# A change to a kernel

A Trainium2 kernel in raw Bass. Each change is traced through the code before it is run; then its result is given, and at the end why.

## The inputs

From the reference program:

~~~python
D_MODEL = 1024
BATCH = 1
SEQ = 256
DEPTH = 2
DEC_BATCH = 8
DEC_SEQ = 16
PAST_LEN = 256
CHUNK = 64
N_HEADS = 16
HEAD_DIM = D_MODEL // N_HEADS
D_FF = 2816
CONV_K = 31
N_A = DEPTH // 2
N_B = DEPTH - N_A
N_SUB = 3
ALPHA = float((2 * DEPTH) ** 0.25)
BETA = float((8 * DEPTH) ** -0.25)
Q_BLOCK = 128
LN_EPS = 1e-5
kernel_name = 'yoco_conformer_fox_stream_step'
_drawn_inputs = setup_inputs
def setup_inputs(seed: int = 0) -> dict:
    key = jax.random.key(seed)
    ks = jax.random.split(key, 40)
    n = lambda i, shape, s: jax.random.normal(ks[i], shape, jnp.float32) * s
    D = D_MODEL
    return {
        'x_prompt': n(0, (BATCH, SEQ, D), 1.0),
        'x_sample': n(1, (DEC_BATCH, DEC_SEQ, D), 1.0),
        'cache_conv': n(2, (N_A, DEC_BATCH, CONV_K - 1, D), 0.5),
        'cache_k': n(3, (DEC_BATCH, PAST_LEN, N_HEADS, HEAD_DIM), 1.0),
        'cache_v': n(4, (DEC_BATCH, PAST_LEN, N_HEADS, HEAD_DIM), BETA),
        'cache_logf': jax.nn.log_sigmoid(3.0 + n(5, (DEC_BATCH, PAST_LEN, N_HEADS), 1.0)),
        'c_prompt': n(6, (BATCH, D), 1.0),
        'c_sample': n(7, (DEC_BATCH, D), 1.0),
        'w_ada': n(8, (DEPTH, D, N_SUB * 3 * D), 0.1 * D ** -0.5),
        'b_ada': n(9, (DEPTH, N_SUB * 3 * D), 0.01),
        'ln_g': 1.0 + n(10, (DEPTH, N_SUB, D), 0.01),
        'ln_b': n(11, (DEPTH, N_SUB, D), 0.01),
        'ffn_w_gate': n(12, (DEPTH, 2, D, D_FF), D ** -0.5),
        'ffn_w_up': n(13, (DEPTH, 2, D, D_FF), D ** -0.5),
        'ffn_w_down': n(14, (DEPTH, 2, D_FF, D), BETA * D_FF ** -0.5),
        'pw1_w': n(15, (N_A, D, 2 * D), D ** -0.5),
        'pw1_b': n(16, (N_A, 2 * D), 0.01),
        'dw_w': n(17, (N_A, CONV_K, D), CONV_K ** -0.5),
        'dw_b': n(18, (N_A, D), 0.01),
        'conv_ln_g': 1.0 + n(19, (N_A, D), 0.01),
        'conv_ln_b': n(20, (N_A, D), 0.01),
        'pw2_w': n(21, (N_A, D, D), BETA * D ** -0.5),
        'pw2_b': n(22, (N_A, D), 0.01),
        'w_ada_kv': n(23, (D, 2 * D), 0.1 * D ** -0.5),
        'b_ada_kv': n(24, (2 * D,), 0.01),
        'w_k': n(25, (D, D), D ** -0.5),
        'w_v': n(26, (D, D), BETA * D ** -0.5),
        'w_f': n(27, (D, N_HEADS), D ** -0.5),
        'b_f': jnp.linspace(1.0, 6.0, N_HEADS, dtype=jnp.float32) + n(28, (N_HEADS,), 0.01),
        'w_q': n(29, (N_B, D, D), D ** -0.5),
        'w_o': n(30, (N_B, D, D), BETA * D ** -0.5),
    }
def setup_inputs(seed=0):
    import zlib
    import numpy as np
    out = dict(_drawn_inputs(seed))
    spreads = {}
    factors = {'cache_logf': 8.0,
     'b_ada': 3.721,
     'pw1_b': 5.351,
     'dw_b': 8.0,
     'conv_ln_g': 8.0,
     'conv_ln_b': 8.0,
     'pw2_b': 7.823,
     'b_ada_kv': 3.964}
    for name, (base, spread) in spreads.items():
        noise = np.random.default_rng([zlib.crc32(name.encode()), seed]).standard_normal(out[name].shape)
        drawn = base * np.exp(spread * noise) if base else spread * noise
        out[name] = __import__('jax').numpy.asarray(drawn.astype(out[name].dtype))
    for name, factor in factors.items():
        out[name] = (out[name] * factor).astype(out[name].dtype)
    return out
~~~

## The kernel

This version passes the check below. Parts that the changes do not touch are left out, as marked.

~~~python
from contextlib import ExitStack
import numpy as np
import concourse.bass as bass
from concourse import mybir
F32 = mybir.dt.float32
F32R = mybir.dt.float32r
ALU = mybir.AluOpType
ACT = mybir.ActivationFunctionType
AX = mybir.AxisListType
P = 128
D = 1024
KT = D // P
SEQ = 256
DB, DS = 8, 16
T = SEQ + DB * DS
FF = 2816
FT = FF // P
PAST = 256
H, HD = 16, 64
# ... lines 20 to 22 left out
UROW = HIST + SEQ + DB * (HIST + DS)
UW = UROW + 2
UR = UROW - 2
NG = 1 + DB
# ... lines 27 to 29 left out
RING = 4
DOWN_K = ((0, 8), (8, 7), (15, 7))
FFN_UNITS = 2 * FT + 3 * KT
NK = PAST + DS
# ... lines 34 to 38 left out
U_K = U_FFN1 + FFN_UNITS
U_V = U_K + KT
U_FFN2 = U_V + KT
# ... lines 42 to 65 left out
C_ID, C_ONES, C_SEL9, C_SELH, C_MP, C_MS, C_ONE = 0, 128, 256, 265, 521, 649, 665
N_CONST = 793
def build_program(nc, W, ADA, par_d, con_d, x_d, c_d, conv_d, cw_d, kt_d, v_d, lf_d, wf_d,
                  y_o, kT_o, v_o, lf_o, conv_o, ncp_d, ncs_d):
    with ExitStack() as ctx:
        place = [(nc.sbuf_base + 31) // 32 * 32]
        def at(name, shape, offset, dt=F32):
            return nc.alloc_sbuf_tensor_at(name, shape, dt, offset=offset)
        def sb(name, shape, dt=F32):
            n = int(np.prod(shape[1:])) * 4
            o = place[0]
            place[0] += (n + 31) // 32 * 32
            return at(name, shape, o, dt)
        def sem(name):
            return ctx.enter_context(nc.semaphore(name))
        xa = sb("xa", [P, KT, T])
        z = sb("z", [P, KT, T])
        hH = sb("hH", [P, KT, T], F32R)
        hL = sb("hL", [P, KT, T], F32R)
        raw = sb("raw", [P, RING, UNIT])
        wH = sb("wH", [P, RING, UNIT], F32R)
        wL = sb("wL", [P, RING, UNIT], F32R)
        araw = sb("araw", [P, 2, 4, 256])
        hid = place[0]
        hidH = sb("hidH", [P, FT, T], F32R)
        hidL = sb("hidL", [P, FT, T], F32R)
        BLK = KT * T * 4
        land = at("land", [P, FIRST_CHUNKS, 2, 4, 256], hid)
        h32 = at("h32", [P, KT, T], hid + 3 * BLK)
        uF = at("uF", [P, KT, UW], hid)
        taps4 = at("taps4", [P, 2, QUADS, P], hid + 4 * KT * UW)
        conv_in = at("conv_in", [P, KT, DB, HIST], hid + 4 * BLK)
        u4 = at("u4", [P, 2, 4, UW], hid + 3 * BLK)
        conv_st = at("conv_st", [P, KT, HIST * NG], hid + 3 * BLK + 32 * UW)
        assert 4 * KT * UW + 8 * QUADS * P <= 3 * BLK
        assert 3 * BLK + 32 * UW + 4 * KT * HIST * NG <= 2 * FT * T * 4
        kvH = at("kvH", [P, KT, T], hid, F32R)
        kvL = at("kvL", [P, KT, T], hid + BLK, F32R)
        kv32 = at("kv32", [P, KT, T], hid + 2 * BLK)
        kF = at("kF", [P, KT, T], hid + 3 * BLK)
        vS = at("vS", [P, 3, D], hid + 4 * BLK)
# ... lines 107 to 112 stand in the diff
        lf_e = at("lf_e", [H, T], hL_off + 8 * T)
        lf_g = at("lf_g", [H, T], hL_off + 12 * T)
        lf_n = at("lf_n", [H, T], hL_off + 16 * T)
        q32 = at("q32", [P, KT, T], hid)
        o = hid + BLK
        qP = at("qP", [P, 2, 2, SEQ], o)
        VP = at("VP", [P, 2, 2, P], o + 4096)
        KP = at("KP", [P, 2, SEQ], o + 6144)
        knS = at("knS", [P, 2, KT, DS], o + 8192)
        Kn = at("Kn", [P, KT, DB * DS], o + 12288)
        KTb = at("KTb", [P, 2, KT, PAST], o + 16384)
        Vb = at("Vb", [P, 2, 2, D], o + 32768)
        o += 49152
        prS = at("prS", [P, 4, 512], hH_off)
        PT = at("PT", [P, 2, 512], hH_off + 8192)
        Vn = at("Vn", [DS, 2, D], hL_off)
        assert o <= hid + 2 * FT * T * 4
        par = sb("par", [P, N_PAR])
        con = sb("con", [P, N_CONST])
        mods = sb("mods", [P, KT * N_VEC, NG])
        craw = sb("craw", [P, KT, 32])
        cact = sb("cact", [P, KT, 32])
        wf = sb("wf", [P, KT, H])
        Am = sb("Am", [P, 2, KT, NG])
        Bm = sb("Bm", [P, 2, KT, NG])
        Gm = sb("Gm", [P, 2, KT, NG])
        gA = sb("gA", [P, 7 * KT])
        bA = sb("bA", [P, 7 * KT])
        sg = sb("sg", [P, 2, T])
        tmp = sb("tmp", [P, 2, T])
        epS = sb("epS", [P, 2, DB * DS])
        zs = sb("zs", [P, T])
        rstd = sb("rstd", [P, T])
        mS = sb("mS", [P, T])
        msq = sb("msq", [P, T])
        cS = sb("cS", [P, T])
# ... lines 149 to 162 stand in the diff
        bank = [ctx.enter_context(nc.psum_tensor(f"bank{i}", [P, 512], F32)) for i in range(8)]
        MEAN, VAR, ADB = bank[6], bank[4], bank[7]
        def pcol(name, c=0, n=1):
            a = PAR[name][0]
            return par[:, bass.ds(a + c, n)]
        par_in, wf_in, con_in, x_in, c_in, convc_in, lf_in, conv_out = (sem(n) for n in (
            "par_in", "wf_in", "con_in", "x_in", "c_in", "convc_in", "lf_in", "conv_out"))
        land_in = [sem(f"land_in{i}") for i in range(FIRST_CHUNKS)]
        w_in = [sem(f"w_in{i}") for i in range(RING)]
        w_hi = sem("w_hi")
        w_lo = sem("w_lo")
        w_used = sem("w_used")
        a_in = [sem(f"a_in{i}") for i in range(2)]
        a_mm, a_ev, a_tr, a_mod = (sem(n) for n in ("a_mm", "a_ev", "a_tr", "a_mod"))
        cact_ok, init_dve, init_pool = sem("cact_ok"), sem("init_dve"), sem("init_pool")
        z_ready = sem("z_ready")
        c_mm, cs_done, xc_done, xcp_done, y0_done = (sem(n) for n in (
            "c_mm", "cs_done", "xc_done", "xcp_done", "y0_done"))
        sq_done, sqs_done, ys_done, mean_ok, var_ok, msq_done = (sem(n) for n in (
            "sq_done", "sqs_done", "ys_done", "mean_ok", "var_ok", "msq_done"))
        ms_done, sd_done = sem("ms_done"), sem("sd_done")
        vr_done, rs_done, zc_done, zn_done = (sem(n) for n in (
            "vr_done", "rs_done", "zc_done", "zn_done"))
        ab0_done, ab_done, hp_done, hs1_done, hs_done, hh_done, hl_done, xa_done = (sem(n) for n in (
            "ab0_done", "ab_done", "hp_done", "hs1_done", "hs_done", "hh_done", "hl_done", "xa_done"))
        sm_done = sem("sm_done")
        gm_done = sem("gm_done")
        ep1_done = sem("ep1_done")
        sg_done = [sem(f"sg_done{i}") for i in range(4)]
        prod = [sem(f"prod{i}") for i in range(4)]
        hidh = [sem(f"hidh{i}") for i in range(4)]
        hidl = [sem(f"hidl{i}") for i in range(4)]
        hist_ok, sig_done, u_done, cv_mm, convst_ok = (sem(n) for n in (
            "hist_ok", "sig_done", "u_done", "cv_mm", "convst_ok"))
        taps_in = [sem(f"taps_in{i}") for i in range(2)]
        u4_in = [sem(f"u4_in{i}") for i in range(2)]
# ... lines 199 to 204 stand in the diff
        kp_in, vp_in, sk_in, sv_in = ([sem(f"{n}{i}") for i in range(2)] for n in ("kp_in", "vp_in", "sk_in", "sv_in"))
        om_done, o_mm = sem("om_done"), sem("o_mm")
        s_mm, nm_done, p_done, ri_done, pn_done, t_mm, pt_done, pv_mm, o_done = (sem(n) for n in (
            "s_mm", "nm_done", "p_done", "ri_done", "pn_done", "t_mm", "pt_done", "pv_mm", "o_done"))
        y_done = sem("y_done")
        GATE_VEC = [V_L0 + 2, V_L0 + 5, V_L0 + 8, V_L1 + 2, V_L1 + 5, V_L1 + 8]
# ... lines 211 to 220 left out
        def streams(ap):
            return ap.rearrange("p k (b t) -> p k b t", b=DB)
# ... lines 223 to 230 left out
        def width(kind, j):
            return P * (1 + j % 2) if kind == "p" else NK
        def window(ap, q):
            return (ap[:, q:q + SEQ],
                    ap[:, HIST + SEQ:UROW].rearrange("p (b t) -> p b t", b=DB)[:, :, q:q + DS])
        def over_tokens(ap, k):
            return ap.unsqueeze(3).to_broadcast([P, k, DB, DS])
# ... lines 238 to 243 left out
        def _(sp):
# ... lines 245 to 248 left out
            def w_units(n, count, wait=True):
                for j in range(count):
                    w_unit(n + j, j % RING, wait)
# ... lines 252 to 255 left out
            def ffn(fi):
                u, (c, na, nd) = FFN_U[fi], FFN_ADA[fi]
                if fi not in (0, 2):
                    w_units(u, RING)
                with sp.Fori(0, na) as i:
                    ada_chunk(c + i)
                    w_units(u + RING + RING * i, RING)
                if na < 11:
                    with sp.Fori(na, 11) as i:
                        w_units(u + RING + RING * i, RING)
                if nd:
                    with sp.Fori(0, 2) as i:
                        for dd in range(4):
                            ada_chunk(c + na + 4 * i + dd)
                            for j in range(3):
                                w_unit(u + 48 + 12 * i + 3 * dd + j, (3 * dd + j) % RING)
                else:
                    with sp.Fori(0, 5) as i:
                        w_units(u + 48 + RING * i, RING)
            sp.dma_start(craw[:], c_d).then_inc(c_in, 16)
            sp.dma_start(par[:], par_d).then_inc(par_in, 16)
            sp.dma_start(con[:], con_d).then_inc(con_in, 16)
            for p, c in enumerate(FIRST):
                for j in range(2):
                    sp.dma_start(land[:, c, j], ADA[2 * c + j]).then_inc(land_in[c], 16)
                if p == 1:
                    sp.dma_start(z[:], x_d).then_inc(x_in, 16)
                    w_units(U_FFN0, RING, wait=False)
            ffn(0)
            sp.dma_start(wf[:], wf_d).then_inc(wf_in, 16)
            sp.wait_ge(mean_ok, 1)
# ... lines 287 to 296 left out
            for i in range(4):
                w_units(U_PW1 + RING + RING * i, RING)
                for d in (2 * i - 1, 2 * i):
                    if d >= 0:
                        conv_tile(d)
            w_units(U_PW2 + RING, RING)
            conv_tile(KT - 1)
            sp.wait_ge(convst_ok, 1)
# ... lines 305 to 316 stand in the diff
            sp.dma_start(v_o.rearrange("(t p) n -> p t n", p=P), vS[:]).then_inc(kv_out, 16)
# ... lines 318 to 336 stand in the diff
            def next_k(b, s):
                sp.wait_ge(s_mm, JP + 2 * b - 2)
                stream_k(b, s)
            def next_v(b, s):
                sp.wait_ge(pv_mm, JP + 2 * b - 2)
                stream_v(b, s)
# ... lines 343 to 346 left out
            w_units(U_O, RING)
# ... lines 348 to 370 left out
            w_units(U_O + RING, RING)
# ... lines 372 to 378 left out
        def _(pool):
            g = nc.gpsimd
            g.memset(qbd[:], 0.0).then_inc(init_pool, 1)
            def center(n, q):
# ... lines 383 to 385 left out
                if q == 0:
                    g.tensor_tensor(z[:, 0, :], z[:, 0, :], cS[:], ALU.subtract).then_inc(y0_done, 1)
                else:
                    ks = slice(2 * q, 2 * q + 2)
                    g.tensor_tensor(xa[:, ks, :], xa[:, ks, :], cS[:].unsqueeze(1).to_broadcast([P, 2, T]),
                                    ALU.subtract).then_inc(xcp_done, 1)
            def add_tile(n, k):
                pool.wait_ge(z_ready, 2 + KT * n + k + 1)
                if k == 2:
                    g.tensor_tensor(zs[:], z[:, 1, :], z[:, 2, :], ALU.add).then_inc(ys_done, 1)
                elif k > 2:
                    pool.wait_ge(ys_done, 5 * n + k - 2)
                    g.tensor_tensor(zs[:], zs[:], z[:, k, :], ALU.add).then_inc(ys_done, 1)
            def add_square(n, k):
                pool.wait_ge(sq_done, KT * n + k + 1)
                if k == 1:
                    g.tensor_tensor(sqs[:], sqb[:, 0], sqb[:, 1], ALU.add).then_inc(sqs_done, 1)
                else:
                    pool.wait_ge(sqs_done, 6 * n + k - 1)
                    g.tensor_tensor(sqs[:], sqs[:], sqb[:, k % 2], ALU.add).then_inc(sqs_done, 1)
# ... lines 406 to 411 left out
            def modulate(mi):
# ... lines 413 to 416 left out
                for k0, nk in PARTS:
# ... lines 418 to 425 left out
                    g.tensor_tensor(dd, streams(z[:, ks, SEQ:T]),
                                    over_tokens(Am[:, mi % 2, ks, 1:NG], nk), ALU.mult).then_inc(hs1_done, nk)
                    pool.wait_ge(hs1_done, KT * mi + k0 + nk)
                    g.tensor_tensor(dd, dd, over_tokens(Bm[:, mi % 2, ks, 1:NG], nk), ALU.add)\
# ... lines 430 to 442 left out
            for k in range(KT):
                op = g.tensor_copy(uF[:, k, HIST + SEQ:UROW].rearrange("p (b t) -> p b t", b=DB)[:, :, 0:HIST],
# ... lines 445 to 452 left out
            for k in range(KT):
                g.tensor_copy(conv_st[:, k, 0:HIST], uF[:, k, SEQ:SEQ + HIST])
                op = g.tensor_copy(conv_st[:, k, HIST:].rearrange("p (b t) -> p b t", b=DB),
                                   uF[:, k, HIST + SEQ:UROW].rearrange("p (b t) -> p b t", b=DB)[:, :, DS:DS + HIST])
# ... lines 457 to 461 left out
            modulate(3)
            pool.wait_ge(f_mm, 1)
            pool.wait_ge(hl_done, 8 * M_KV + 8)
            modulate(4)
            residual(3)
            sums(4)
            modulate(5)
            residual(4)
            def pair_q(pr, s):
                for hh in range(2):
                    rows = slice(HD * hh, HD * hh + HD)
                    g.tensor_copy(qP[rows, s, hh, :], q32[rows, pr, 0:SEQ]).then_inc(qp_done, 1)
                    pool.wait_ge(qp_done, 2 * pr + hh + 1)
            def block_q(b, s):
                g.tensor_copy(knS[:, s], Kn[:, :, bass.ds(DS * b, DS)]).then_inc(qbd_done, 1)
                pool.wait_ge(qbd_done, 3 * b + 1)
                for hh in range(2):
                    rows = slice(HD * hh, HD * hh + HD)
                    g.tensor_copy(qbd[rows, s, :, DS * hh:DS * hh + DS], q32[rows, :, bass.ds(SEQ + DS * b, DS)])\
                        .then_inc(qbd_done, 1)
                    pool.wait_ge(qbd_done, 3 * b + hh + 2)
            g.memset(qP[:], 0.0).then_inc(init_pool, 1)
            pool.wait_ge(init_pool, 2)
            for s in range(2):
# ... lines 486 to 504 left out
        def _(act):
            a = nc.scalar
            def refill(n, slot, wait_used=True):
# ... lines 508 to 510 left out
                a.activation(wH[:, slot, :], raw[:, slot, :], ACT.Copy).then_inc(w_hi, 1)
            def landed(n, slot):
                return 4 * n - 4 * slot + 16
            def ada_evac(c, bank=ADB):
                act.wait_ge(a_mm, c + 1)
                a.activation(adaS[:], bank[:, 0:256], ACT.Copy).then_inc(a_ev, 1)
            def ada_mods(c, bank=ADB, place=None):
                act.wait_ge(a_tr, (c if place is None else place) + 1)
                for j in range(2):
                    op = a.activation(mods[:, 2 * c + j, :], bank[:, 256 + 16 * j:256 + 16 * j + NG], ACT.Identity,
                                      bias=pcol("b_ada", 2 * c + j))
                op.then_inc(a_mod, 1)
            def shift(n):
                act.wait_ge(c_mm, n + 1)
                a.activation(cS[:], MEAN[:, 0:T], ACT.Copy, scale=float(KT)).then_inc(cs_done, 1)
            def square(n, k):
# ... lines 527 to 532 left out
                a.activation(sqb[:, k % 2], z[:, k, :], ACT.Square).then_inc(sq_done, 1)
            def mean_square(n, following=None):
                act.wait_ge(mean_ok, n + 1)
                a.activation(mS[:], MEAN[:, 0:T], ACT.Copy).then_inc(ms_done, 1)
                act.wait_ge(ms_done, n + 1)
                a.activation(msq[:], mS[:], ACT.Square).then_inc(msq_done, 1)
# ... lines 539 to 542 left out
            def split_h(m, mi, src, dst):
                if mi:
                    act.wait_ge(ab_done, mi)
                for k0, nk in PARTS:
# ... lines 547 to 561 left out
                    a.activation(dst[:, k0:k0 + nk, :], src[:, k0:k0 + nk, :], ACT.Copy).then_inc(hh_done, nk)
# ... lines 563 to 569 left out
            def ffn(fi):
                u, (c, na, nd) = FFN_U[fi], FFN_ADA[fi]
                def gate_up(i, with_ada, mods_of=None):
                    for j in range(2):
# ... lines 574 to 576 left out
                        a.activation(sg[:, j, :], bank[2 * j][:, 0:T], ACT.Silu).then_inc(sg_done[fi], 1)
# ... lines 578 to 580 left out
                        a.activation(hidH[:, f, :], tmp[:, j, :], ACT.Copy).then_inc(hidh[fi], 1)
# ... lines 582 to 606 left out
                            square(n_ln, dd - 1)
                    if dd == 0:
                        shift(n_ln)
                    elif dd == 1:
                        square(n_ln, 0)
                square(n_ln, KT - 1)
                mean_square(n_ln, (ACT.Sigmoid, None, None, None)[fi])
            act.wait_ge(c_in, 16)
            a.activation(cact[:], craw[:], ACT.Silu).then_inc(cact_ok, 1)
            act.wait_ge(par_in, 16)
            act.wait_ge(con_in, 16)
            first_mods(0)
            split_h(M_S0, 0, h32, hH)
            ffn(0)
            split_h(M_S1, 1, h32, hH)
            act.wait_ge(hl_done, 8 * M_S1 + 8)
            for d in range(KT):
                j, n = d % 2, U_PW1 + 2 * d
                if d == 3:
                    shift(1)
                act.wait_ge(w_used, n + 2)
                act.wait_ge(u_done, d + 1)
                a.activation(sg[:, j, :], bank[2 * j + 1][:, 0:T], ACT.Sigmoid,
# ... lines 630 to 649 left out
            for k0, nk in PARTS:
# ... lines 651 to 655 left out
                a.activation(hH[:, k0:k0 + nk, :], h32[:, k0:k0 + nk, :], ACT.Copy).then_inc(hh_done, nk)
# ... lines 657 to 672 left out
            a.activation(lf_e[:], lf_e[:], ACT.Exp, scale=-1.0).then_inc(lfe_done, 1)
            act.wait_ge(lfe_done, 1)
            a.activation(lf_g[:], lf_e[:], ACT.Ln, bias=1.0).then_inc(lfg_done, 1)
            with act.Fori(0, 2) as i:
                for j in range(RING):
                    n = U_K + RING * i + j
# ... lines 679 to 685 stand in the diff
                    n = U_V + RING * half + j
                    refill(n + RING, j)
                for t in range(3):
                    a.activation(vS[:, t, half * 512:(half + 1) * 512], bank[3 * half + t][:, :], ACT.Copy)\
                        .then_inc(vs_done, 1)
# ... lines 691 to 696 stand in the diff
                    n = U_Q + RING * i + j
                    act.wait_ge(w_used, n + 1)
                    a.activation(q32[:, RING * i + j, :], bank[j][:, 0:T], ACT.Copy, scale=HD ** -0.5)\
                        .then_inc(q_done, 1)
                    refill(n + RING, j)
            def soft(kind, i, j):
# ... lines 703 to 708 left out
                for hh in range(parts):
                    op = a.activation(prS[:, slot, hh * w:hh * w + w], bank[slot][:, hh * w:hh * w + w], ACT.Exp,
                                      bias=nmx[:, slot, hh:hh + 1], accum_out=rsm[:, slot, hh:hh + 1])
                op.then_inc(p_done, 1)
            def evac_t(kind, i, j):
                J, w = job(kind, i, j), 2 * width("p", j) if kind == "p" else 3 * P
                act.wait_ge(t_mm, J + 1)
                a.activation(PT[:, j % 2, 0:w], bank[4 + j % 2][:, 0:w], ACT.Copy).then_inc(pt_done, 1)
# ... lines 717 to 747 left out
        def _(dve):
# ... lines 749 to 754 left out
            def refill(n, slot):
                dve.wait_ge(w_hi, n + 1)
                v.tensor_tensor(wL[:, slot, :], raw[:, slot, :], wH[:, slot, :].bitcast(F32), ALU.subtract)\
                    .then_inc(w_lo, 1)
            def center(n, k0, nk):
                dve.wait_ge(cs_done, n + 1)
                v.tensor_tensor(xa[:, k0:k0 + nk, :], xa[:, k0:k0 + nk, :],
                                cS[:].unsqueeze(1).to_broadcast([P, nk, T]), ALU.subtract).then_inc(xc_done, 1)
            def normalise(n, h=None):
                def mean_out(k0, nk):
                    ks = slice(k0, k0 + nk)
                    v.tensor_tensor(z[:, ks, :], z[:, ks, :],
                                    mS[:].unsqueeze(1).to_broadcast([P, nk, T]), ALU.subtract)\
                        .then_inc(zc_done, nk)
                def scaled(k0, nk):
                    ks = slice(k0, k0 + nk)
                    dve.wait_ge(zc_done, KT * n + k0 + nk)
                    v.tensor_tensor(z[:, ks, :], z[:, ks, :],
                                    rstd[:].unsqueeze(1).to_broadcast([P, nk, T]), ALU.mult).then_inc(zn_done, nk)
# ... lines 774 to 778 left out
                v.tensor_tensor(rstd[:], VAR[:, 0:T], msq[:], ALU.subtract).then_inc(vr_done, 1)
# ... lines 780 to 799 left out
            def prepare_first(pair):
# ... lines 801 to 803 left out
                gg = pcol("ln_g", 2 * pair, 2).unsqueeze(2).to_broadcast([P, 2, NG])
                bb = pcol("ln_b", 2 * pair, 2).unsqueeze(2).to_broadcast([P, 2, NG])
# ... lines 806 to 808 left out
            def prepare(mi):
# ... lines 810 to 812 left out
                gg = pcol("ln_g", e * KT, KT).unsqueeze(2).to_broadcast([P, KT, NG])
                bb = pcol("ln_b", e * KT, KT).unsqueeze(2).to_broadcast([P, KT, NG])
# ... lines 815 to 822 left out
            def rest(m, src, hi, lo, k0, nk):
                ks = slice(k0, k0 + nk)
                dve.wait_ge(hh_done, KT * m + k0 + nk)
                v.tensor_tensor(lo[:, ks, :], src[:, ks, :], hi[:, ks, :].bitcast(F32), ALU.subtract)\
# ... lines 827 to 836 left out
            def add_residual(r, d, src, par2, bias=None):
# ... lines 838 to 842 left out
                if bias is None:
                    v.scalar_tensor_tensor(z[:, d, 0:SEQ], src[:, 0:SEQ], G[:, d, 0:1], xa[:, d, 0:SEQ],
                                           ALU.mult, ALU.add)
                    v.tensor_tensor(epS[:, par2].rearrange("p (b t) -> p b t", b=DB),
                                    src[:, SEQ:T].rearrange("p (b t) -> p b t", b=DB),
                                    G[:, d, 1:NG].unsqueeze(2).to_broadcast([P, DB, DS]), ALU.mult)\
                        .then_inc(ep1_done, 1)
                else:
                    v.tensor_scalar(z[:, d, 0:SEQ], src[:, 0:SEQ], bias, G[:, d, 0:1], ALU.add, ALU.mult)
                    v.scalar_tensor_tensor(epS[:, par2].rearrange("p (b t) -> p b t", b=DB),
                                           src[:, SEQ:T].rearrange("p (b t) -> p b t", b=DB), bias,
                                           G[:, d, 1:NG].unsqueeze(2).to_broadcast([P, DB, DS]),
# ... lines 855 to 859 left out
            def ffn(fi):
                u, (c, na, nd) = FFN_U[fi], FFN_ADA[fi]
                r, n_ln = FFN_SUB[fi], FFN_LN[fi]
                with dve.Fori(0, 11) as i:
                    for j in range(2):
# ... lines 865 to 867 left out
                        v.tensor_tensor(tmp[:, j, :], sg[:, j, :], bank[2 * j + 1][:, 0:T], ALU.mult)\
# ... lines 869 to 872 left out
                        v.tensor_tensor(hidL[:, f, :], tmp[:, j, :], hidH[:, f, :].bitcast(F32), ALU.subtract)\
# ... lines 874 to 915 left out
            def conv_out_tile(d):
# ... lines 917 to 921 left out
                else:
                    dve.wait_ge(cs_done, 2)
                    v.scalar_tensor_tensor(z[:, d, :], acc, b, cS[:], ALU.add, ALU.subtract).then_inc(z_ready, 1)
            for d in range(KT):
# ... lines 926 to 929 left out
                v.scalar_tensor_tensor(uP, A[:, 0:SEQ], pcol("pw1_b", d), sg[:, j, 0:SEQ], ALU.add, ALU.mult)
                v.scalar_tensor_tensor(uS, A[:, SEQ:T].rearrange("p (b t) -> p b t", b=DB),
                                       pcol("pw1_b", d), sg[:, j, SEQ:T].rearrange("p (b t) -> p b t", b=DB),
# ... lines 933 to 958 left out
            step(v.tensor_scalar(lf_l[:], bank[6][0:H, 0:T], par[0:H, PAR["b_f"][0]:PAR["b_f"][0] + 1], None,
# ... lines 960 to 963 left out
            step(v.tensor_tensor(lf_n[:], lf_m[:], lf_g[:], ALU.subtract))
            dve.wait_ge(lf_in, 16)
            step(v.tensor_copy(lfS[:, :, PAST:NK], lf_n[:, SEQ:T].rearrange("h (b t) -> h b t", b=DB)))
            one_row = pcol("ln_g", 0)[0:H, :]
            for b in range(DB):
                v.tensor_tensor_scan(lfS[:, b, :], one_row.to_broadcast([H, NK]), lfS[:, b, :], 0.0,
                                     ALU.mult, ALU.subtract).then_inc(ncum_done, 1)
            v.tensor_tensor_scan(lfP[:], one_row.to_broadcast([H, SEQ]), lf_n[:, 0:SEQ], 0.0,
                                 ALU.mult, ALU.subtract).then_inc(ncum_done, 1)
# ... lines 973 to 978 stand in the diff
            ffn(2)
            for n in range(U_Q + RING, U_O + RING):
                refill(n, n % RING)
            def row_max(kind, i, j):
                slot, w = j % 4, width(kind, j)
                dve.wait_ge(s_mm, job(kind, i, j) + 1)
# ... lines 985 to 990 left out
            def norm(kind, i, j):
# ... lines 992 to 996 left out
                if kind == "p":
                    pr = prS[:, slot, 0:2 * w].rearrange("p (h w) -> p h w", h=2)
                    v.tensor_tensor(pr, pr, rin[:, slot, :].unsqueeze(2).to_broadcast([P, 2, w]), ALU.mult)\
# ... lines 1000 to 1009 left out
            def out_stream(i, j):
                dve.wait_ge(o_mm, 4 * i + j + 1)
                for hh in range(2):
                    rows = slice(HD * hh, HD * hh + HD)
                    src = bank[4 + (j + 1) % 2][rows, 384:512].rearrange("p (k c) -> p k c", k=4)
                    op = v.tensor_copy(z[rows, 4 * (j % 2):4 * (j % 2) + 4, bass.ds(SEQ + DS * (2 * i + j // 2), DS)],
                                       src[:, :, DS * hh:DS * hh + DS])
# ... lines 1017 to 1040 left out
        def _(pe):
            mm = nc.tensor.matmul
            def tile_w(ring, slot, k):
                return ring[:, slot, k * P:(k + 1) * P]
            def unit(n, slot, out, movH, movL, k0=0, nk=8, start=True, stop=True, ready=None):
                pe.wait_ge(w_lo, n + 1)
                for k in range(nk):
                    if ready is not None and k % 2 == 0:
                        pe.wait_ge(hl_done, KT * ready + k + 2)
                    for q, (w, m) in enumerate(((wH, movH), (wH, movL), (wL, movH))):
                        op = mm(out, tile_w(w, slot, k), m[:, k0 + k, :],
                                start=start and k == 0 and q == 0, stop=stop and k == nk - 1 and q == 2)
                op.then_inc(w_used, 1)
            def lead(n0, movH, movL, ready, before={}):
                def three(j, k):
                    for q, (w, m) in enumerate(((wH, movH), (wH, movL), (wL, movH))):
                        op = mm(bank[j][:, 0:T], tile_w(w, j, k), m[:, k, :],
# ... lines 1058 to 1074 left out
            def ada_mm(c, tile, waits, bank=ADB, read=None):
# ... lines 1076 to 1078 left out
                for half in range(2):
                    waits(half)
                    for j in range(4):
                        op = mm(bank[32 * j:32 * j + 32, 0:256], cact[:, 4 * half + j, :], tile[:, half, j, :],
                                start=half == 0, stop=half == 1)
                op.then_inc(a_mm, 1)
            def ada_tr(c, bank=ADB):
                pe.wait_ge(a_ev, c + 1)
                for j in range(2):
                    op = mm(bank[:, 256 + 16 * j:256 + 16 * j + NG], adaS[:, P * j:P * j + P],
                            con[:, C_SEL9:C_SEL9 + NG], start=True, stop=True)
# ... lines 1090 to 1095 left out
            def shift(n):
                pe.wait_ge(z_ready, 2 + KT * n + 1)
                mm(MEAN[:, 0:T], ones, z[:, 0, :], start=True, stop=True).then_inc(c_mm, 1)
            def stats(n):
                pe.wait_ge(ys_done, 5 * (n + 1))
                mm(MEAN[:, 0:T], ones, zs[:], start=True, stop=False)
                pe.wait_ge(sqs_done, 6 * (n + 1))
                mm(VAR[:, 0:T], ones, sqs[:], start=True, stop=False)
                pe.wait_ge(z_ready, 2 + KT * (n + 1))
                mm(MEAN[:, 0:T], ones, z[:, KT - 1, :], start=False, stop=True).then_inc(mean_ok, 1)
                pe.wait_ge(sq_done, KT * (n + 1))
                mm(VAR[:, 0:T], ones, sqb[:, 1], start=False, stop=True).then_inc(var_ok, 1)
            def ffn(fi):
# ... lines 1109 to 1131 left out
                for dd in range(KT):
                    pe.wait_ge(z_ready, KT * FFN_LN[fi] + dd + 1)
                    for j, (k0, nk) in enumerate(DOWN_K):
                        n = u + 2 * FT + 3 * dd + j
                        pe.wait_ge(hidl[fi], k0 + nk)
                        unit(n, (3 * dd + j) % RING, bank[4 + dd % 2][:, 0:T], hidH, hidL, k0, nk,
                             start=j == 0, stop=j == 2)
                        if nd and j == 0:
                            ada_mm(c + na + dd, araw, ring_waits(c + na + dd))
                        if nd and j == 1:
                            ada_tr(c + na + dd)
                        if j == 0 and dd == 1:
                            shift(FFN_LN[fi])
                stats(FFN_LN[fi])
            pe.wait_ge(con_in, 16)
            pe.wait_ge(cact_ok, 1)
            def first_pair(pair):
                for p in (2 * pair, 2 * pair + 1):
                    c = FIRST[p]
                    ada_mm(p, land[:, c], lambda half, c=c: pe.wait_ge(land_in[c], 32), (ADB, MEAN)[p % 2], p - 1)
                    if p % 2:
                        ada_tr(p - 1, (ADB, MEAN)[(p - 1) % 2])
                ada_tr(p, (ADB, MEAN)[p % 2])
            def first_two_pairs():
# ... lines 1156 to 1158 left out
            def taps(d):
# ... lines 1160 to 1163 left out
                for part in range(2):
                    for q in range(QUADS):
                        for g in range(4):
                            rows = slice(32 * g, 32 * g + 32)
                            src = window(u4[:, s, g], 4 * q)[part]
                            acc = out[rows, 0:SEQ] if part == 0 else \
                                out[rows, SEQ:T].rearrange("p (b t) -> p b t", b=DB)
                            op = mm(acc, taps4[:, s, q, rows], src, start=q == 0, stop=q == QUADS - 1)
# ... lines 1172 to 1201 left out
            for k in range(KT):
                if k % 2 == 0:
                    pe.wait_ge(hl_done, KT * M_KV + k + 2)
                op = mm(bank[6][0:H, 0:T], wf[:, k, :], kv32[:, k, :], start=k == 0, stop=k == KT - 1)
            op.then_inc(f_mm, 1)
            lead(U_K, kvH, kvL, M_KV)
            for j in range(RING):
                pe.wait_ge(kf_done, j + 1)
                unit(U_K + RING + j, j, bank[j][:, 0:T], kvH, kvL)
            for half in range(2):
                if half == 0:
                    pe.wait_ge(kf_done, KT)
                for j in range(RING):
                    n = U_V + RING * half + j
                    pe.wait_ge(w_lo, n + 1)
                    for t in range(3):
                        tok = slice(P * t, P * t + P)
                        for kk in range(2):
                            k = 2 * j + kk
                            for q, (h, w) in enumerate(((kvH, wH), (kvH, wL), (kvL, wH))):
                                op = mm(bank[3 * half + t][:, :], h[:, k, tok],
                                        w[:, j, 512 * kk:512 * kk + 512],
                                        start=k == 0 and q == 0, stop=k == KT - 1 and q == 2)
                    op.then_inc(w_used, 1)
            pe.wait_ge(vs_done, 4)
            ffn(2)
            lead(U_Q, hH, hL, M_S4)
            for j in range(RING):
# ... lines 1230 to 1235 stand in the diff
                if kind == "p":
# ... lines 1237 to 1247 stand in the diff
                    hf = j % 2
# ... lines 1249 to 1263 stand in the diff
                pe.wait_ge(pn_done, J + 1)
                if kind == "s" and (not isinstance(i, int) or J >= JP + 3):
                    pe.wait_ge(o_done, J - 2)
                w = 2 * width("p", j) if kind == "p" else NK
                for c0 in range(0, w, P):
                    n = min(P, w - c0)
                    op = nc.tensor.transpose(bank[4 + j % 2][0:n, c0:c0 + P], prS[:, j % 4, c0:c0 + n], ident)
                op.then_inc(t_mm, 1)
            def values(kind, i, j):
# ... lines 1273 to 1280 left out
                if kind == "p":
# ... lines 1282 to 1284 left out
                    for hh in range(2):
                        rows = slice(HD * hh, HD * hh + HD)
                        for t in range(1 + qt):
                            c0 = (hh * (1 + qt) + t) * P
                            op = mm(bank[6][rows, 0:P], VP[:, s, t, rows], PT[:, j % 2, c0:c0 + P],
                                    start=t == 0, stop=t == qt)
                else:
                    hf = j % 2
                    if hf == 0:
                        pe.wait_ge(sv_in[s], 32 * i + 32)
                    for t in range(3):
                        rr = P if t < 2 else DS
                        for kk in range(4):
                            pair = slice(P * (4 * hf + kk), P * (4 * hf + kk) + P)
                            V = Vb[:, s, t, pair] if t < 2 else Vn[:, s, pair]
                            c0 = t * P + 32 * kk
                            op = mm(bank[6][32 * kk:32 * kk + 32, 0:P], PT[0:rr, j % 2, c0:c0 + 32], V,
                                    start=t == 0, stop=t == 2)
                op.then_inc(pv_mm, 1)
            def turn(kind, i, j):
                pe.wait_ge(om_done, 4 * i + j + 1)
                nc.tensor.transpose(bank[4 + (j + 1) % 2][:, 384:512], om[:, j % 2, :], ident).then_inc(o_mm, 1)
# ... lines 1307 to 1335 left out
def _weight_stream(i):
# ... lines 1337 to 1351 left out
    square(U_K, i["w_k"])
    W[U_V:U_V + KT] = i["w_v"].reshape(4, 2, P, 2, 512).transpose(3, 0, 2, 1, 4).reshape(KT, P, UNIT)
# ... lines 1354 to 1365 left out
def _constants():
    con = np.zeros((P, N_CONST), np.float32)
    r = np.arange(P)
    con[:, C_ID:C_ID + P] = np.eye(P)
    con[:, C_ONES:C_ONES + P] = 1.0 / D
    for g in range(NG):
        con[32 * np.arange(4) + g, C_SEL9 + g] = 1.0
# ... lines 1373 to 1378 stand in the diff
def kernel(**inputs):
    import concourse.bacc as bacc
    from concourse.bass_utils import run_bass_kernel_spmd as run
    i = {k: np.asarray(v) for k, v in inputs.items()}
    par = np.zeros((P, N_PAR), np.float32)
    def put(name, a):
# ... lines 1385 to 1395 left out
    par[0:H, PAR["b_f"][0]] = i["b_f"]
    ada = np.concatenate([i["w_ada"][0], i["w_ada_kv"], i["w_ada"][1]], 1)
    ada = ada.reshape(2, 4, P, CHUNKS, 256).transpose(3, 0, 2, 1, 4).reshape(2 * CHUNKS, P, 4, 256)
    x = np.concatenate([i["x_prompt"].reshape(SEQ, D), i["x_sample"].reshape(DB * DS, D)], 0)
    c = np.zeros((32, D), np.float32)
    c[0:1], c[1:NG] = i["c_prompt"], i["c_sample"]
    def fm(a):
        return np.ascontiguousarray(a.reshape(-1, KT, P).transpose(2, 1, 0))
    arrays = {
        "W": _weight_stream(i), "ADA": np.ascontiguousarray(ada), "par_d": par, "con_d": _constants(),
        "x_d": fm(x), "c_d": fm(c),
        "conv_d": fm(i["cache_conv"][0].reshape(DB * HIST, D)).reshape(P, KT, DB, HIST),
        "cw_d": _tap_blocks(i["dw_w"][0]),
        "kt_d": np.ascontiguousarray(
            i["cache_k"].reshape(DB, PAST, KT, P).transpose(0, 3, 2, 1)),
        "v_d": i["cache_v"].reshape(DB, PAST, D),
        "lf_d": np.ascontiguousarray(i["cache_logf"].transpose(2, 0, 1)),
        "wf_d": np.ascontiguousarray(i["w_f"].reshape(KT, P, H).transpose(1, 0, 2)),
    }
    outs = {"y_o": (P, KT, T), "kT_o": (P, KT, T), "v_o": (T, D), "lf_o": (H, T), "conv_o": (P, KT, HIST * NG)}
# ... lines 1416 to 1423 stand in the diff
        return np.asarray(a).transpose(2, 1, 0).reshape(-1, D)
    y, k, v, lf, cv = rows(r["y_o"]), rows(r["kT_o"]), r["v_o"], r["lf_o"].T, rows(r["conv_o"])
    return (y[:SEQ].reshape(1, SEQ, D), y[SEQ:].reshape(DB, DS, D),
            cv[:HIST].reshape(1, 1, HIST, D),
            k[:SEQ].reshape(1, SEQ, H, HD), v[:SEQ].reshape(1, SEQ, H, HD), lf[:SEQ].reshape(1, SEQ, H),
            cv[HIST:].reshape(1, DB, HIST, D),
            k[SEQ:].reshape(DB, DS, H, HD), v[SEQ:].reshape(DB, DS, H, HD), lf[SEQ:].reshape(DB, DS, H))
~~~

## The check

Each version is built for the chip and then run in the instruction-level simulator with its race detector on. The run must end, and the outputs must be finite and agree with the reference within bounds. A version can fail by a data race, a semaphore race, a deadlock, NaN or inf, wrong values, a read of memory that it has not written, or a refusal by the build. The simulator fills memory that was never written with NaN and refuses most reads of bytes that still belong to an earlier tile.

## Change 1, to the kernel above

~~~diff
--- before.py
+++ after.py
@@ -107,6 +107,10 @@
         hH_off = hH.manual_sbuf_range[0]
         lfS = at("lfS", [H, DB, NK], hH_off)
         lfP = at("lfP", [H, SEQ], hH_off + DB * NK * 4)
+        lfSL = at("lfSL", [H, DB, NK], hH_off, F32R)
+        lfPL = at("lfPL", [H, SEQ], hH_off + DB * NK * 4, F32R)
+        lfSH = at("lfSH", [H, DB, NK], hid + 4 * BLK, F32R)
+        lfPH = at("lfPH", [H, SEQ], hid + 4 * BLK + DB * NK * 4, F32R)
         hL_off = hL.manual_sbuf_range[0]
         lf_l = at("lf_l", [H, T], hL_off)
         lf_m = at("lf_m", [H, T], hL_off + 4 * T)
@@ -149,14 +153,15 @@
         sqb = sb("sqb", [P, 2, T])
         sqs = sb("sqs", [P, T])
         eps = sb("eps", [P, 1])
+        conR = at("conR", [P, N_CONST], con.manual_sbuf_range[0], F32R)
         adaS = sb("adaS", [P, 256])
         qbd = sb("qbd", [P, 2, KT, 2 * DS])
         nmx = sb("nmx", [P, 4, 2])
         rsm = sb("rsm", [P, 4, 2])
         rin = sb("rin", [P, 4, 2])
-        ncS = at("ncS", [H, 2, NK], sg.manual_sbuf_range[0])
+        ncS = at("ncS", [2 * H, 2, NK], sg.manual_sbuf_range[0], F32R)
         om = at("om", [P, 2, P], tmp.manual_sbuf_range[0])
-        ncP = at("ncP", [1, 2, 2, SEQ], zs.manual_sbuf_range[0])
+        ncP = at("ncP", [2, 2, 2, SEQ], zs.manual_sbuf_range[0], F32R)
         assert place[0] <= nc.sbuf_usable_end, place[0] - nc.sbuf_usable_end
         ident = con[:, C_ID:C_ID + P]
         ones = con[:, C_ONES:C_ONES + P]
@@ -199,6 +204,7 @@
         silu_done = sem("silu_done")
         kf_done, vs_done, f_mm, lf_chain, lfe_done, lfg_done, ncum_done, lfo_done = (sem(n) for n in (
             "kf_done", "vs_done", "f_mm", "lf_chain", "lfe_done", "lfg_done", "ncum_done", "lfo_done"))
+        nch_done, ncl_done, conr_done = sem("nch_done"), sem("ncl_done"), sem("conr_done")
         kv_out, nc_out, fin_out = sem("kv_out"), sem("nc_out"), sem("fin_out")
         q_done, qp_done, qbd_done = sem("q_done"), sem("qp_done"), sem("qbd_done")
         kn_in = sem("kn_in")
@@ -305,12 +311,15 @@
             sp.dma_start(conv_o, conv_st[:]).then_inc(conv_out, 16)
             ffn(1)
             sp.dma_start(lfS[:, :, 0:PAST], lf_d).then_inc(lf_in, 16)
-            w_units(U_K + RING, RING)
-            sp.wait_ge(ncum_done, NG)
-            sp.dma_start(ncs_d, lfS[:]).then_inc(nc_out, 16)
-            sp.dma_start(ncp_d, lfP[:]).then_inc(nc_out, 16)
+            w_units(U_K + RING, 2 * RING)
+            sp.wait_ge(nch_done, 2)
+            sp.dma_start(ncs_d[0], lfSH[:].bitcast(F32)).then_inc(nc_out, 16)
+            sp.dma_start(ncp_d[0], lfPH[:].bitcast(F32)).then_inc(nc_out, 16)
+            sp.wait_ge(ncl_done, 2)
+            sp.dma_start(ncs_d[1], lfSL[:].bitcast(F32)).then_inc(nc_out, 16)
+            sp.dma_start(ncp_d[1], lfPL[:].bitcast(F32)).then_inc(nc_out, 16)
             sp.dma_start(lf_o, lf_n[:]).then_inc(nc_out, 16)
-            w_units(U_V, 3 * RING)
+            w_units(U_V + RING, 2 * RING)
             sp.wait_ge(kf_done, KT)
             sp.dma_start(kT_o, kF[:]).then_inc(kv_out, 16)
             sp.wait_ge(vs_done, 6)
@@ -318,19 +327,19 @@
             ffn(2)
             w_units(U_Q + RING, RING)
             sp.wait_ge(kv_out, 32)
-            sp.wait_ge(nc_out, 48)
+            sp.wait_ge(nc_out, 80)
             sp.wait_ge(hl_done, 8 * M_S4 + 8)
             sp.wait_ge(xa_done, 5 * KT)
             def prompt_k(pr, s):
                 sp.dma_start(KP[:, s], kT_o[:, pr, 0:SEQ]).then_inc(kp_in[s], 16)
-                sp.dma_start(ncP[:, s], ncp_d[bass.ds(2 * pr, 2), :].rearrange("(a h) s -> a h s", a=1))\
+                sp.dma_start(ncP[:, s].bitcast(F32), ncp_d[:, bass.ds(2 * pr, 2), :])\
                     .then_inc(kp_in[s], 16)
             def prompt_v(pr, s):
                 sp.dma_start(VP[:, s], v_o[0:SEQ, bass.ds(P * pr, P)].rearrange("(t p) n -> p t n", p=P))\
                     .then_inc(vp_in[s], 16)
             def stream_k(b, s):
                 sp.dma_start(KTb[:, s], kt_d[b]).then_inc(sk_in[s], 16)
-                sp.dma_start(ncS[:, s], ncs_d[:, b, :]).then_inc(sk_in[s], 16)
+                sp.dma_start(ncS[:, s].bitcast(F32), ncs_d[:, :, b, :].rearrange("a h n -> (a h) n")).then_inc(sk_in[s], 16)
             def stream_v(b, s):
                 sp.dma_start(Vb[:, s], v_d[b].rearrange("(t p) n -> p t n", p=P)).then_inc(sv_in[s], 16)
                 sp.dma_start(Vn[:, s], v_o[bass.ds(SEQ + DS * b, DS), :]).then_inc(sv_in[s], 16)
@@ -679,7 +688,10 @@
                     act.wait_ge(w_used, n + 1)
                     a.activation(kF[:, RING * i + j, :], bank[j][:, 0:T], ACT.Copy).then_inc(kf_done, 1)
                     refill(n + RING, j)
-            act.wait_ge(nc_out, 48)
+            act.wait_ge(ncum_done, NG)
+            a.activation(lfSH[:], lfS[:], ACT.Copy).then_inc(nch_done, 1)
+            a.activation(lfPH[:], lfP[:], ACT.Copy).then_inc(nch_done, 1)
+            act.wait_ge(nc_out, 80)
             split_h(M_S3, 4, kv32, hH)
             for half in range(2):
                 for j in range(RING):
@@ -691,6 +703,9 @@
             act.wait_ge(kv_out, 32)
             ffn(2)
             split_h(M_S4, 5, h32, hH)
+            act.wait_ge(con_in, 16)
+            a.activation(conR[:, C_SELH:N_CONST], con[:, C_SELH:N_CONST], ACT.Copy)
+            a.activation(conR[:, C_ID:C_ID + P], con[:, C_ID:C_ID + P], ACT.Copy).then_inc(conr_done, 1)
             act.wait_ge(xa_done, 5 * KT)
             with act.Fori(0, 2) as i:
                 for j in range(RING):
@@ -973,6 +988,9 @@
             modulate(4)
             for n in range(U_K + RING, U_V + RING):
                 refill(n, n % RING)
+            dve.wait_ge(nch_done, 2)
+            v.tensor_tensor(lfSL[:], lfS[:], lfSH[:].bitcast(F32), ALU.subtract).then_inc(ncl_done, 1)
+            v.tensor_tensor(lfPL[:], lfP[:], lfPH[:].bitcast(F32), ALU.subtract).then_inc(ncl_done, 1)
             rest_h(M_S3, kv32, hH, hL)
             for n in range(U_V + RING, U_FFN2 + RING):
                 refill(n, n % RING)
@@ -1230,6 +1248,7 @@
                 pe.wait_ge(q_done, j + 1)
                 unit(U_Q + RING + j, j, bank[j][:, 0:T], hH, hL)
             pe.wait_ge(q_done, KT)
+            pe.wait_ge(conr_done, 1)
             def scores(kind, i, j):
                 J, S, w = job(kind, i, j), bank[j % 4], width(kind, j)
                 s = j // 2
@@ -1237,11 +1256,12 @@
                     if j % 2 == 0:
                         pe.wait_ge(kp_in[s], 32 * i + 32)
                         pe.wait_ge(qp_done, 4 * i + 2 * s + 2)
-                    mm(S[:, 0:2 * w], con[0:1, C_ONE:C_ONE + P], ncP[0:1, s, :, 0:w], start=True, stop=False)
+                    mm(S[:, 0:2 * w], conR[0:2, C_ONE:C_ONE + P], ncP[:, s, :, 0:w], start=True, stop=False)
                     qt = j % 2
+                    mm(S[:, 0:2 * w].rearrange("p (h c) -> p h c", h=2)[:, :, w - P:w], conR[:, C_ID:C_ID + P],
+                       conR[:, C_MP:C_MP + P].unsqueeze(1).to_broadcast([P, 2, P]), start=False, stop=False)
                     for hh in range(2):
                         c0 = hh * w
-                        mm(S[:, c0 + w - P:c0 + w], ident, con[:, C_MP:C_MP + P], start=False, stop=False)
                         op = mm(S[:, c0:c0 + w], qP[:, s, hh, P * qt:P * qt + P], KP[:, s, 0:w],
                                 start=False, stop=hh == 1)
                 else:
@@ -1249,15 +1269,15 @@
                     if hf == 0:
                         pe.wait_ge(sk_in[s], 32 * i + 32)
                         pe.wait_ge(qbd_done, 6 * i + 3 * s + 3)
-                    mm(S[:, 0:NK], con[0:H, C_SELH + P * hf:C_SELH + P * hf + P], ncS[:, s, :],
+                    mm(S[:, 0:NK], conR[0:2 * H, C_SELH + P * hf:C_SELH + P * hf + P], ncS[:, s, :],
                        start=True, stop=False)
+                    mm(S[:, PAST:NK], conR[:, C_ID:C_ID + P], conR[:, C_MS:C_MS + DS], start=False, stop=False)
                     for kk in range(4):
                         mm(S[32 * kk:32 * kk + 32, 0:PAST], qbd[:, s, 4 * hf + kk, :], KTb[:, s, 4 * hf + kk, :],
                            start=False, stop=False)
                     for kk in range(4):
-                        mm(S[32 * kk:32 * kk + 32, PAST:NK], qbd[:, s, 4 * hf + kk, :],
-                           knS[:, s, 4 * hf + kk, :], start=False, stop=False)
-                    op = mm(S[:, PAST:NK], ident, con[:, C_MS:C_MS + DS], start=False, stop=True)
+                        op = mm(S[32 * kk:32 * kk + 32, PAST:NK], qbd[:, s, 4 * hf + kk, :],
+                                knS[:, s, 4 * hf + kk, :], start=False, stop=kk == 3)
                 op.then_inc(s_mm, 1)
             def transposes(kind, i, j):
                 J = job(kind, i, j)
@@ -1373,6 +1393,7 @@
     con[:, C_ONE:C_ONE + P] = 1.0
     for hf in range(2):
         con[8 * hf + r // DS, C_SELH + P * hf + r] = 1.0
+        con[H + 8 * hf + r // DS, C_SELH + P * hf + r] = 1.0
     con[:, C_MP:C_MP + P] = np.where(r[None, :] <= r[:, None], 0.0, NEG)
     con[:, C_MS:C_MS + DS] = np.where(np.arange(DS)[None, :] <= (r % DS)[:, None], 0.0, NEG)
     return con
@@ -1416,8 +1437,8 @@
     nc = bacc.Bacc("TRN2", target_bir_lowering=False, num_devices=1)
     args = [nc.dram_tensor(n, a.shape, F32, kind="ExternalInput").ap() for n, a in arrays.items()]
     args += [nc.dram_tensor(n, s, F32, kind="ExternalOutput").ap() for n, s in outs.items()]
-    args.append(nc.dram_tensor("ncp_d", (H, SEQ), F32, kind="Internal").ap())
-    args.append(nc.dram_tensor("ncs_d", (H, DB, NK), F32, kind="Internal").ap())
+    args.append(nc.dram_tensor("ncp_d", (2, H, SEQ), F32, kind="Internal").ap())
+    args.append(nc.dram_tensor("ncs_d", (2, H, DB, NK), F32, kind="Internal").ap())
     build_program(nc, *args)
     r = run(nc, [arrays], core_ids=[0]).results[0]
     def rows(a):
~~~

### Trace

1. Hunks in order.
 - Names: lfSL/lfPL alias lfS/lfP in hH. lfSH/lfPH lie at hid+4*BLK. conR aliases con. ncS becomes 32 partitions and ncP 2, both F32R. New semaphores are nch_done, ncl_done and conr_done.
 - SP: weight units regrouped around four nc stores plus lf_o; nc_out threshold 48 becomes 80; prompt_k and stream_k read two planes.
 - ACT: two hi copies before the nc_out wait; two in-place con copies before the q loop.
 - DVE: two lo subtracts before rest_h.
 - PE: waits conr_done; bias and mask matmuls become F32R; masks move earlier.
 - Host: second selector rows; ncp_d and ncs_d gain a leading 2.

2. SP unit coverage. U_V = U_K+8 and U_FFN2 = U_V+8. Before, the units were U_K+4..U_K+7, then U_V..U_V+11. Now `w_units(U_K + RING, 2 * RING)` gives U_K+4..U_V+3, and `w_units(U_V + RING, 2 * RING)` gives U_V+4..U_V+11. No unit is lost or doubled. Each call starts on a multiple of 4 from its base, so `j % RING` keeps the slots.

3. Could the new waits form a cycle? ACT's K loop refills n+4 for n = U_K..U_K+7, so it needs raw units up to U_V+3 before it reaches `act.wait_ge(ncum_done, NG)`. SP issues all of those before `sp.wait_ge(nch_done, 2)`. DVE's refills U_K+4..U_V+3 need only w_hi from that same ACT loop, and they precede its wait for nch_done. The nine scans come earlier on DVE. ACT then raises nch_done to 2, DVE raises ncl_done to 2, SP issues five stores, and nc_out reaches 5*16 = 80. ACT and SP both wait for exactly 80. Had U_V..U_V+3 stayed behind the SP wait, ACT would have starved; the regrouping closes that.

4. Space at hid+4*BLK. BLK = 8*384*4 = 12288. lfSH takes 8*272*4 = 8704 bytes and lfPH 1024, together 9728, inside the BLK that vS uses. kF ends at hid+4*BLK, so K copies do not touch it. Earlier owner: hidL of ffn(1). Its PE reads precede the U_K units on PE, and ACT has waited for `w_used` of those units. Matmuls complete in program order, as the Trainium skill's "TensorE: Matmul & The Clock Gate" states. Later owner: vS, written by ACT after `act.wait_ge(nc_out, 80)`, when the stores of lfSH and lfPH have landed.

5. In-place lo. `v.tensor_tensor(lfSL[:], lfS[:], lfSH[:].bitcast(F32), ...)` reads and writes the same elements in the same order. ACT's reads of lfS are finished by nch_done 2. The scans on DVE itself are also complete, because ACT waited for nine ncum_done before producing nch_done; that matters since DVE program order alone does not protect a read after write. hH is overwritten by split_h(M_S3) only after nc_out 80. rest_h writes hL, where lf_n sits, only after hh_done from that split. lf_n was finished before the scans' chain, so lf_o still reads complete data.

6. DRAM planes. ncs_d[0] is [16,8,272], equal to lfSH; ncp_d[0] is [16,256]. stream_k takes `[:, :, b, :]` as [2,16,272]; the a stride is 16 times the h stride (DB*NK), so `(a h)` merges into 32 rows. prompt_k takes [2,2,256] into ncP[:, s], also [2,2,256]. Reads follow `sp.wait_ge(nc_out, 80)`. Each slot still receives two DMAs, so thresholds 32*i+32 hold. A float32r destination would count as a cast, barred on a HWDGE queue; both sides are F32 through bitcast.

7. Aliased scratch. ncP spans 2*2*256*4 = 4096 bytes per partition as before, over zs, rstd and mS (4608). ncS uses 2176 of sg's 3072. Only the partition counts grow; readers of those scratch buffers were full-width and are covered by the same xa_done and hl_done waits.

8. conR. ACT copies columns 265..792 and 0..127 in place. Could PE be reading them? Statistics use 128..255, and ada_tr uses 256..264; neither is copied. Printed uses of ident, MP, MS, SELH and ONE are in attention, after `pe.wait_ge(conr_done, 1)`. The first copy has no increment, but ACT is a strict FIFO and the second carries it, a form also used by ada_mods. The source bytes come from con_d, guarded by con_in.

9. Prompt scores. For j even, w = 128: bias writes 256 columns with start=True, and the mask covers both heads at 0:128. For j odd, w = 256: bias fills 512 columns, and the rearranged slice 128:256 hits columns 128..255 and 384..511, matching the old two masks. The stationary `conR[0:2, C_ONE...]` holds ones on both rows, so hi+lo is summed. QK matmuls then accumulate with start=False.

10. Stream scores. For hf = 0 and r = 127, the selector rows are 7 and 16+7 = 23; for hf = 1 they are 15 and 31. The stationary uses rows 0:32, matching ncS: head hi plus head lo. Only the first matmul has start=True and it spans 272 columns, so the mask at 256..271 accumulates. Masking before QK leaves unmasked columns at +0 and masked ones finite and hugely negative.

11. Stop flags. Quadrants 0..2 now never see a stop; only kk == 3 sets it on 96..127. Is this harmful? "PSUM — Partial Sum Buffer" in the Trainium skill states that last_mm has no observable effect and allows a synchronised mid-group read. s_mm rides on the last matmul, which completes after the others. The next group in the bank begins with start=True over all quadrants.

12. Precision. The old bias was a plain F32 product. The new one multiplies exact ones by an F32R high part and an F32R remainder, so only the remainder's rounding is lost. Cumulative values in the hundreds or low thousands leave errors far below a score's tolerance. NEG may be rounded, but its exact size does not matter.

13. Operand legality. Both operands of each changed bias or mask matmul are F32R; widths 256, 512, 272, 16 and 2*128 are even and within 512; outputs span 128 partitions. Start columns 265, 521, 649 and 665 are 4-byte aligned. The Trainium skill does not say whether the builder demands that a DMA-fed F32R operand have an F32R writer. ncS and ncP carry values already rounded by ACT or DVE, so their contents are right.

14. Weighing. Ordering, counts and arithmetic all close. The riskiest new access is lfSH in the vS block, closed by `act.wait_ge(nc_out, 80)`; the remaining doubt is a build rule about F32-typed DMA writes feeding F32R matmuls. The forecast is a pass.

Verdict before the run: it passes the check (chance of passing: 77 in 100).

### Result

The version read memory that it had not written, or went out of bounds.

~~~text
RuntimeError: Attempt to read data for sbuf tensor con_94 (id: 51) accessed memory that's potentially conflicting with
  - conR_115 (line 73, 
~~~

## Trying a fix

The message, cut after "line 73,", names a read through con_94 of memory that conflicts with conR_115; line 73 is the allocation in `at`, not the read. Change 1 lays conR over con. ACT writes columns 265..792 and then 0..127 through conR, after which `ident`, a view of con, is still read by the transposes in `transposes` and `turn`; even ACT's second copy reads con after conR was written. Which of these reads stopped the run is not shown. The F32R copy needs bytes of its own. A new `sb` tile would be likely too large for the space left. In the attention layout `o` ends at hid+61440, with 6144 of 67584 bytes unused; conR needs 3172. The lfS/lfSL and lfP/lfPL aliases are read only under the new name after the in-place write.

~~~diff
--- before.py
+++ after.py
@@ -131,5 +131,5 @@
         PT = at("PT", [P, 2, 512], hH_off + 8192)
         Vn = at("Vn", [DS, 2, D], hL_off)
-        assert o <= hid + 2 * FT * T * 4
+        assert o + 4 * N_CONST <= hid + 2 * FT * T * 4
         par = sb("par", [P, N_PAR])
         con = sb("con", [P, N_CONST])
@@ -154,5 +154,5 @@
         sqs = sb("sqs", [P, T])
         eps = sb("eps", [P, 1])
-        conR = at("conR", [P, N_CONST], con.manual_sbuf_range[0], F32R)
+        conR = at("conR", [P, N_CONST], o, F32R)
         adaS = sb("adaS", [P, 256])
         qbd = sb("qbd", [P, 2, KT, 2 * DS])
~~~

con keeps its bytes, so `ident` and `ones` are never read from conR's writes. The new place starts where vS and Vb end. Its earlier owner, hidL of ffn(2), is likely ordered before `split_h(M_S4, 5, h32, hH)`, since h32 depends on the closing statistics. ffn(3) rewrites it after the scores are consumed. Left-out waits and a second fault in the F32R score path remain the risks, but a pass is likely. Chance of passing: 84 in 100.

The patched version stopped with an error in the simulator.

~~~text
RuntimeError: Attempt to read from psum tensor bank0 but that data is in the middle of an accumulation group. 
~~~

### A second try, on top of the first

The first try's fault is gone: the con_94/conR_115 message no longer appears, and a fault it hid shows. bank0 is read inside an open accumulation group. In the stream branch of `scores` the bias matmul opens the group on all 128 partitions. Before change 1, the final mask matmul closed it on all 128. The change moved the mask and left `stop=kk == 3`, which closes only partitions 96..127; the score readers on 0..95 meet an open group. Trace step 11 judged only the chip's behaviour. The last matmul on each quadrant must close that quadrant, as `ada_mm` does with `stop=half == 1` for each j. Its 16 columns suffice: the prompt branch already closes a bank with a matmul on one head's columns. That branch and `values` close every partition they read.

~~~diff
--- before.py
+++ after.py
@@ -1278,5 +1278,5 @@
                     for kk in range(4):
                         op = mm(S[32 * kk:32 * kk + 32, PAST:NK], qbd[:, s, 4 * hf + kk, :],
-                                knS[:, s, 4 * hf + kk, :], start=False, stop=kk == 3)
+                                knS[:, s, 4 * hf + kk, :], start=False, stop=True)
                 op.then_inc(s_mm, 1)
             def transposes(kind, i, j):
~~~

All four quadrants now end with a stop, each on the last matmul that touches it, and s_mm still rides on kk == 3, issued last. No wait, count or byte of space changes. The open point is whether a group opened across 128 partitions may be closed by quadrants; `ada_mm` shows separate quadrant stops, though with separate starts. Values and precision of the F32R bias path remain unproved, a modest risk. Chance of passing: 87 in 100.

The patched version passed the check.

The run confirms that the check accepts the group once each quadrant has its own stop, and conR on separate bytes; the patched version was not run on a chip. By step 11's rule stop changes nothing there, so this patch only quiets the check. No wait is added, and of the change only the placing of conR over con and `stop=kk == 3` are given up. The order behind hidL and before ffn(3) rests partly on left-out lines, as the first try partly says.

## Why change 1 failed

Two rules decide the case. The messages name the two faults; the exact extent of each rule is inferred from them and from the runs. The simulator refuses most reads under one tensor's name of bytes last written under another's. By this rule ACT's second copy, which the first try names among the reads, is no fault: it reads columns 0..127 of con, which the first copy did not write. Before the change no printed line laid an alias over con, so `ident` and the masks kept one owner.

In the simulator, with matmuls issued as this kernel issues them, data in a bank may be read only when the accumulation group that wrote it is closed on the partitions read, and a stop closes only the quadrants that its matmul writes. A stop on some columns of the bank is enough: the last prompt matmul covers one head's columns on all 128 partitions. Before the change the stream group ended with `op = mm(S[:, PAST:NK], ident, con[:, C_MS:C_MS + DS], start=False, stop=True)`, which wrote every quadrant.

A chip has no tensor names. The in-place copy leaves 0.0 and 1.0 in the identity, and the printed transposes are ordered behind it by conr_done. Setting stop has no observable effect on hardware either. By the printed code only the checker objects to both; not run on a chip.

The trace in hindsight. Step 8 went wrong. It asked only whether PE could read during the copy, and answered with "Printed uses of ident, MP, MS, SELH and ONE are in attention, after `pe.wait_ge(conr_done, 1)`". That order puts the transposes' reads of ident behind conR's write to the same columns. Listing each later read by name would have shown that scores had moved to conR while transposes and turn kept ident.

Step 5 met the same pattern harmlessly: lfSL overwrites lfS, and no printed line reads lfS afterwards. The patched version keeps that alias and passes.

Step 11 saw that three quadrants never get a stop, and then answered for the chip alone. Its rule holds there, but the simulator keeps its own account of open groups, and that is what the version is checked against. The first fault hid this one.

Step 13's doubt about F32 DMA writes under F32R names was not what failed: the patched version passes with those stores and loads as the change wrote them. Step 14 named the lfSH access as the riskiest and a build rule as the remaining doubt, and left out both the alias over con and the missing stops.

To carry over. When a change lays a new tensor over a live one and writes through the new name, list every later read of those bytes, including views such as ident, and check that each uses the last writer's name. When it reorders an accumulation group, check that every quadrant that is read still gets a stop on its last matmul. Correct order and unchanged values do not satisfy this checker.
